# A change to a kernel

A Trainium2 kernel in raw Bass. Each change is traced through the code before it is run; then its result is given, and at the end why.

## The inputs

From the reference program:

~~~python
D_MODEL = 1024
BATCH = 1
SEQ = 1024
DEPTH = 1
D_MIX = D_MODEL
D_CONV = D_MIX // 2
CONV_GROUPS = 8
D_GLA = D_MIX - D_CONV
GLA_HEADS = 4
HEAD_V = D_GLA // GLA_HEADS
HEAD_K = HEAD_V // 2
D_GLA_K = GLA_HEADS * HEAD_K
GATE_RANK = 16
GATE_NORMALIZER = 16.0
CHUNK = 64
D_FF = 2816
CONV_WIDTH = 3
EPS = 1e-6
SPLIT_SIZES = (D_CONV, D_CONV, D_CONV,
               D_GLA_K, D_GLA_K, D_GLA, D_GLA,
               GATE_RANK, GATE_RANK)
D_IN = sum(SPLIT_SIZES)
N_MIXERS = 2
RMS_EPS = 1e-6
MLA_HEADS = 8
QK_NOPE_DIM = 128
QK_ROPE_DIM = 64
V_HEAD_DIM = 128
Q_LORA_RANK = 384
KV_LORA_RANK = 256
ROPE_THETA = 10000.0
Q_BLOCK = 128
MLA_WIDTH = MLA_HEADS * V_HEAD_DIM
MLA_QK_DIM = QK_NOPE_DIM + QK_ROPE_DIM
MLA_IN_WIDTH = Q_LORA_RANK + KV_LORA_RANK + QK_ROPE_DIM + MLA_WIDTH
HYENA_WIDTH = D_MODEL
HYENA_ORDER = 2
SHORT_CONV = 3
POS_EMB_DIM = 33
POS_BANDS = (POS_EMB_DIM - 1) // 2
FILTER_HIDDEN = 64
N_DIRS = 2
DECAY_TARGET = 1e-2
FAST_DECAY_PCT = 0.3
def setup_inputs(seed=0):
    out = dict(first_inputs(seed))
    for name, value in second_inputs(seed + 1).items():
        if name != "x":
            out[name + "_2"] = value
    return out
def setup_inputs(seed=0):
    import zlib
    import numpy as np
    out = dict(_drawn_inputs(seed))
    spreads = {}
    factors = {'gate_bias_fwd': 4.613,
     'gate_bias_bwd': 4.299,
     'l0_norm_2': 8.0,
     'l0_q_norm_2': 8.0,
     'l0_kv_norm_2': 8.0,
     'final_norm_2': 5.9}
    for name, (base, spread) in spreads.items():
        noise = np.random.default_rng([zlib.crc32(name.encode()), seed]).standard_normal(out[name].shape)
        drawn = base * np.exp(spread * noise) if base else spread * noise
        out[name] = jnp.asarray(drawn.astype(out[name].dtype))
    for name, factor in factors.items():
        out[name] = (out[name] * factor).astype(out[name].dtype)
    return out
~~~

## The kernel

This version passes the check below. Parts that the changes do not touch are left out, as marked.

~~~python
from contextlib import ExitStack
import concourse.bass as bass
from concourse import mybir
ACT = mybir.ActivationFunctionType
ALU = mybir.AluOpType
AX = mybir.AxisListType
F32 = mybir.dt.float32
F32R = mybir.dt.float32r
U8 = mybir.dt.uint8
P = 128
T = 1024
HT = 512
D = 1024
KT = D // P
# ... lines 15 to 17 left out
HEADS = 4
CH = 64
NCH = T // CH
DMA = 16
EPS = 1e-6
MH = 8
ROPE = 64
QR, KVR = 384, 256
# ... lines 26 to 31 left out
U_OUT = 25
U_FF = 33
U_LOOP = U_FF + 4
# ... lines 35 to 41 left out
C_HN = C_CN + CT
C_BIAS = C_HN + 1
# ... lines 44 to 47 left out
def block_kernel(nc, xT, w_units, cols, w_gate, cos_t, sin_t, ident_t, mask_t, outT):
    ctx = ExitStack()
    with ctx:
        def sem(name):
            return ctx.enter_context(nc.semaphore(name))
        def sb(name, shape, dt=F32):
            return ctx.enter_context(nc.sbuf_tensor(name, shape, dt))
# ... lines 55 to 60 left out
        gates = nc.dram_tensor("gates", (MH, P, T), F32, kind="Internal").ap()
        heads = nc.dram_tensor("heads", (MH, P, T), F32, kind="Internal").ap()
# ... lines 63 to 69 stand in the diff
        wl = sb("wl", [P, RING, 8, P], F32R)
        rstd = sb("rstd", [P, T])
        root = sb("root", [P, T])
        sq = sb("sq", [P, 2, T])
        stat = sb("stat", [P, 4, 4])
# ... lines 75 to 78 left out
        qd, kd, vt, _s, scf, scb, ty, qk1 = over(
            ("qd", [P, T], F32), ("kd", [P, T], F32), ("vt", [P, T], F32), ("pad1", [P, T], F32),
            ("scf", [P, HT], F32), ("scb", [P, HT], F32), ("ty", [P, T], F32), ("qk1", [P, 2, T], F32))
        yo, = over(("yo", [P, KT, T], F32))
# ... lines 83 to 87 left out
        ybh, ybl, qk0, ko, kot, vv, spv1 = over(
# ... lines 89 to 98 left out
        _y, _z, spv0, sc0, dec = over(
# ... lines 100 to 104 left out
        kph, kpl, cost, sint, cl, cq, acc = over(
            ("kph", [P, T], F32R), ("kpl", [P, T], F32R), ("cost", [P, T], F32), ("sint", [P, T], F32),
            ("cl", [P, CT, T], F32R), ("cq", [P, CT, T], F32), ("acc", [P, T], F32))
        _a, _b, knh, knl, rope, qhi = over(
            ("pad6", [P, 4, T], F32), ("pad7", [P, CT, T], F32), ("knh", [P, 2, T], F32R),
            ("knl", [P, 2, T], F32R), ("rope", [P, 2, HT], F32), ("qhi", [P, HT], F32R))
# ... lines 111 to 116 stand in the diff
            return psum[:, 2 * n:2 * n + 2, :].rearrange("p a b -> p (a b)")
        def head_parts(k):
# ... lines 119 to 128 left out
        unit_done = sem("unit_done")
        col_in, const_in, x_in = sem("col_in"), sem("const_in"), [sem(f"x_in{k}") for k in range(KT)]
        ones_set, m01_set, pad_set = sem("ones_set"), sem("m01_set"), sem("pad_set")
        mask_set = sem("mask_set")
        h_hi, h_lo, sq_ready, sq_used = sem("h_hi"), sem("h_lo"), sem("sq_ready"), sem("sq_used")
        root_ready, rstd_ready, evac = sem("root_ready"), sem("rstd_ready"), sem("evac")
        go_silu, spilled = sem("go_silu"), [sem(f"spilled{j}") for j in range(3)]
        gate_done, gate_fn, la_ready, cum_ready = sem("gate_done"), sem("gate_fn"), sem("la_ready"), sem("cum_ready")
        prod_ready, conv_mid, conv_sum = sem("prod_ready"), sem("conv_mid"), sem("conv_sum")
        ya_hi, ya_lo = sem("ya_hi"), sem("ya_lo")
        q_in, k_in, v_in, g_in = sem("q_in"), sem("k_in"), sem("v_in"), sem("g_in")
        exp_q, exp_k, to_last, exp_last = sem("exp_q"), sem("exp_k"), sem("to_last"), sem("exp_last")
        qi_ready, ki_ready, to_first = sem("qi_ready"), sem("ki_ready"), sem("to_first")
        kout_ready = sem("kout_ready")
        kt_done, vt_done, kot_ready, vv_ready = sem("kt_done"), sem("vt_done"), sem("kot_ready"), sem("vv_ready")
# ... lines 144 to 149 stand in the diff
        yo_zero, up_evac, tap_sum = sem("yo_zero"), sem("up_evac"), sem("tap_sum")
# ... lines 151 to 153 left out
        csq_ready, cacc_step, csum_done, c_root, c_rstd = sem("csq_ready"), sem("cacc_step"), sem("csum_done"), sem("c_root"), sem("c_rstd")
# ... lines 155 to 170 left out
        PIECES = (
            ((1, 0, "N1", 6), (2, 0, "R1", 7), (2, 1, "V0", 7), (3, 0, "V1", 6), (3, 1, "K0", 7), (4, 0, "V2", 6),
# ... lines 173 to 178 stand in the diff
            for j, (at, where, kind, bk) in enumerate(PIECES[par]):
                if (at, where) == (step, place) and not (last and par and kind in AHEAD):
                    before = max((k + 1 for k in range(j) if PIECES[par][k][3] == bk), default=bk - 7)
                    found.append((base + j, kind, bk, base + before))
            return found
        def first_banks(number):
# ... lines 185 to 189 left out
        def _(sync):
# ... lines 191 to 218 left out
            for h in range(1, HEADS):
                sync.wait_ge(o_norm, 3 * h)
# ... lines 221 to 225 left out
            for k in range(KT):
                sync.wait_ge(fin_half, k + 1)
                sync.dma_start(outT[k, :, 0:HT], y3[:, k, 0:HT]).then_inc(out_half, DMA)
            sync.wait_ge(out_half, KT * DMA)
# ... lines 230 to 236 stand in the diff
            pool.memset(chunks[0:CH, :, 0:1], 0.0).then_inc(m01_set, 1)
            pool.wait_ge(m01_set, 2)
            pool.memset(chunks[CH:P, :, CH - 1:CH], 0.0).then_inc(m01_set, 1)
            pool.wait_ge(m01_set, 3)
            def split(u, s, slot_, loaded, used):
                pool.wait_ge(w_loaded[s], loaded)
                if used is not None:
                    pool.wait_ge(unit_done, used)
                pool.tensor_tensor(wh[:, slot_], wstage[:, s], ones[:, :].unsqueeze(1).to_broadcast([P, 8, P]),
                                   ALU.mult).then_inc(w_high, 1)
# ... lines 247 to 261 left out
            for h in range(1, HEADS):
                c3 = cum[:, h, :].rearrange("p (n c) -> p n c", c=CH)
                ko3 = ko[:, :].rearrange("p (n c) -> p n c", c=CH)
                pool.wait_ge(cum_ready, 2 * h + 2)
                pool.wait_ge(kt_done, h)
                pool.wait_ge(*((w_split, U_OUT + RING) if h == 1 else (ki_ready, h)))
                for rows, last, signal in ((slice(0, CH), CH - 1, to_first), (slice(CH, P), 0, to_last)):
                    pool.tensor_tensor(ko3[rows], c3[rows, :, last:last + 1].to_broadcast([CH, NCH, CH]),
                                       c3[rows], ALU.subtract).then_inc(signal, 1)
                    pool.wait_ge(to_first, h)
                pool.wait_ge(k_in, 2 * DMA * (h + 1))
                pool.wait_ge(exp_last, h + 1)
                pool.tensor_tensor(ko[:, :], kd[:, :], ko[:, :], ALU.mult).then_inc(kout_ready, 1)
# ... lines 275 to 281 stand in the diff
            for u in range(U_OUT + RING, (U_OUT // 6 + 1) * 6):
                split_one(u)
            def add_tiles(n):
                for k in range(1, KT):
                    pool.wait_ge(sq_ready, n * KT + k + 1)
                    pool.tensor_tensor(root[:, :], root[:, :], sq[:, k % 2, :], ALU.add).then_inc(sq_used, 1)
# ... lines 288 to 303 left out
        def _(pe):
# ... lines 305 to 325 left out
            def sums(out, x, start=True, stop=True):
                for half in range(2):
                    t = slice(half * HT, half * HT + HT)
                    mm = pe.matmul(out[:, t], ones[:, :], x[:, t], start=start, stop=stop)
                return mm
# ... lines 331 to 382 left out
            def gla_scores(h, s):
                qi, ki = ((qk0, qk1)[h % 2][:, n, :] for n in range(2))
# ... lines 385 to 387 left out
                for n in range(4):
                    tok = slice((4 * s + n) * P, (4 * s + n + 1) * P)
                    for way in range(2):
                        rows = slice(CH * way, CH * way + CH)
                        mm = pe.matmul(bank(2 + way)[:, n * P:(n + 1) * P], ki[rows, tok], qi[rows, tok],
                                       start=True, stop=True)
                mm.then_inc(sc_done, 1)
            def gla_output(h):
# ... lines 396 to 402 stand in the diff
                    pe.matmul(slot(0)[:, tok], vv[:, h % 2, tok], sc[:, tok], start=n % 4 == 0, stop=False,
                              skip_group_check=True)
                    for c in (2 * n, 2 * n + 1):
                        tok = slice(c * CH, (c + 1) * CH)
                        mm = pe.matmul(slot(0)[:, tok], spv[:, c, :], qi[:, tok], start=False,
                                       stop=c % 8 == 7, skip_group_check=True)
# ... lines 409 to 415 stand in the diff
                pe.wait_ge(evac, m + 27)
# ... lines 417 to 423 stand in the diff
            for h in range(2):
                gla_turn(h)
# ... lines 426 to 436 left out
            pe.wait_ge(ya_lo, 4)
            pe.wait_ge(sc_masked, 2 * HEADS)
            out_unit(0, range(4))
            gla_norm(HEADS - 2)
# ... lines 441 to 447 stand in the diff
                out_unit(m)
            pe.wait_ge(w_split, U_FF)
            pe.wait_ge(evac, 27 + KT - 1)
            for half in range(2):
                t = slice(half * HT, half * HT + HT)
                for k, (x, xk) in enumerate(Y):
# ... lines 454 to 482 left out
            def ff_group(i, d, first):
                base = i * 12 + (U_LOOP + 6 * d)
# ... lines 485 to 599 left out
            def head_pair(pair, first, last):
                for par in range(2):
                    for n in range(8):
# ... lines 603 to 612 left out
                        elif not (first and par == 0):
# ... lines 614 to 620 stand in the diff
            with pe.Fori(1, 3) as pair:
# ... lines 622 to 671 left out
        def _(act):
            act.dma_start(col[:, :], cols).then_inc(col_in, DMA)
# ... lines 674 to 678 left out
            def high_and_square(src, gain, n, k):
                act.activation(hh[:, k, :], src, ACT.Copy, scale=col[:, gain + k:gain + k + 1]).then_inc(h_hi, 1)
# ... lines 681 to 698 stand in the diff
                    if j == 2:
# ... lines 700 to 702 left out
            with act.Fori(0, 4) as i:
                spills(i)
            act.wait_ge(rstd_ready, 1)
            for g in range(HEADS):
                z = sq[:, g % 2, :]
                act.wait_ge(evac, 14 + g)
                if g:
                    act.wait_ge(la_ready, g)
                act.activation(root[:, :], z, ACT.Abs).then_inc(gate_fn, 1)
                act.wait_ge(gate_fn, 3 * g + 1)
                act.activation(root[:, :], root[:, :], ACT.Exp, scale=-1.0).then_inc(gate_fn, 1)
                act.wait_ge(gate_fn, 3 * g + 2)
                act.activation(root[:, :], root[:, :], ACT.Ln, bias=1.0).then_inc(gate_fn, 1)
            for s in spilled:
                act.wait_ge(s, 4 * DMA)
            for way in range(2):
                rows = slice(CH * way, CH * way + CH)
                act.dma_start(kd[rows, :], mix[6 * P:6 * P + CH, :]).then_inc(k_in, DMA)
# ... lines 721 to 732 stand in the diff
                    act.wait_ge(state_step, 30 * (h - 1))
                last = cum[:, h, :].rearrange("p (n c) -> p n c", c=CH)
                act.activation(dec[0:CH, h % 2, :], last[0:CH, :, CH - 1], ACT.Exp, scale=1 / 16)
                act.activation(dec[CH:P, h % 2, :], last[CH:P, :, 0], ACT.Exp, scale=1 / 16)
                act.wait_ge(to_last, h + 1)
                act.activation(ko[:, :], ko[:, :], ACT.Exp, scale=1 / 16).then_inc(exp_last, 1)
            def decay_k(h):
                act.wait_ge(*((sc_done, 2 * (h - 1)) if h >= 2 else (unit_done, U_OUT)))
                act.activation((qk0, qk1)[h % 2][:, 1, :], cum[:, h, :], ACT.Exp, scale=-1 / 16).then_inc(exp_k, 1)
            def decay_q(h):
                act.wait_ge(*((o_done, h - 1) if h >= 2 else (unit_done, U_OUT)))
                act.activation((qk0, qk1)[h % 2][:, 0, :], cum[:, h, :], ACT.Exp, scale=1 / 16).then_inc(exp_q, 1)
            def turned_kv(h):
# ... lines 746 to 748 left out
                act.activation(kot[:, :], slot(2), ACT.Copy).then_inc(kot_ready, 1)
                act.wait_ge(vt_done, h + 1)
                act.activation(vv[:, h % 2, :], slot(3), ACT.Copy).then_inc(vv_ready, 1)
            def output_high(h):
# ... lines 753 to 761 stand in the diff
            for h in range(HEADS):
                if h + 2 < HEADS:
# ... lines 764 to 766 left out
                if h >= 2:
# ... lines 768 to 777 stand in the diff
            output_high(HEADS - 1)
            for k in range(2):
                act.dma_start(xr[:, k, :], xT[k]).then_inc(xr_in[k], DMA)
            def out_tile(m, b):
                act.wait_ge(unit_done, m + (U_OUT + 1))
                act.activation(yo[:, m, :], slot((b + 1) % 3), ACT.Copy)
# ... lines 784 to 790 stand in the diff
                t = slice(half * HT, half * HT + HT)
                act.wait_ge(*((unit_done, U_FF) if half else (half_done, 1)))
                act.activation(yo[:, KT - 1, t], bank(4 + half), ACT.Copy)
                if half == 0:
                    act.wait_ge(acc_step, KT - 2)
                act.activation(sq[:, 1, t], bank(4 + half), ACT.Square).then_inc(evac if half else half_tile, 1)
                half_roots(half, 6 + half, half + 1)
            def residual(n, gain, source, dest):
                for k in range(KT):
                    act.wait_ge(res_ready, (n - 1) * KT + k + 1)
                    act.dma_start(dest[k], yo[:, k, :]).then_inc(res_out, DMA)
                    if k + 2 < KT:
# ... lines 803 to 810 stand in the diff
                act.wait_ge(a_mul, p + 1)
                act.activation(ah[:, b, :], cc[:, 1, :], ACT.Copy).then_inc(a_hi, 1)
            ff_pair(0, 0)
            ff_pair(1, 1)
            def ff_group(i, d, first):
                for j in range(2):
                    if not first:
                        act.wait_ge(unit_done, i * 12 + (U_LOOP + 6 * d - 6 + 0))
# ... lines 819 to 842 left out
            act.activation(kph[:, :], root[:, :], ACT.Copy).then_inc(kp_hi, 1)
            for n in range(CT):
                act.wait_ge(evac, 39 + n)
                if n >= 2:
                    act.wait_ge(cacc_step, n - 1)
                act.activation(sq[:, n % 2, :], cq[:, n, :], ACT.Square).then_inc(csq_ready, 1)
            def gate_tile(m, r):
                act.wait_ge(evac, m + 44)
# ... lines 851 to 865 stand in the diff
                    g = int(kind[1])
                    act.wait_ge(qp_sum, pair * 4 + (2 * par + g + (3 if kind in AHEAD else 1)))
                    act.activation(qhi[:, :], rope[:, 0, :], ACT.Copy).then_inc(qp_hi, 1)
                    return
                act.wait_ge(piece_done, number + 1)
# ... lines 871 to 878 left out
            def normalise(pair, par, n):
                c = pair * 16 + (8 * par + n)
                act.wait_ge(s_inv, c + 1)
                act.activation(pp[:, n % 4, :], pp[:, n % 4, :], ACT.Copy,
                               scale=stat[:, n % 4, 3:4]).then_inc(p_ready, 1)
# ... lines 884 to 912 left out
            def head_pair(pair, first, last):
                for par in range(2):
                    before = (pair, 0) if par else (pair - 1, 1)
                    for n in range(8):
# ... lines 917 to 942 left out
                        if last and par and n >= 3:
                            if n == 3:
                                act.wait_ge(piece_done, 4 * PAIR)
# ... lines 946 to 953 stand in the diff
            head_pair(0, True, False)
            with act.Fori(1, 3) as pair:
# ... lines 956 to 971 left out
            for m in range(KT - 1):
# ... lines 973 to 976 left out
                act.activation(y3[:, m, :], y3[:, m, :], ACT.Copy,
                               scale=col[:, C_FIN + m:C_FIN + m + 1]).then_inc(y_scaled, 1)
            for half in range(2):
# ... lines 980 to 983 left out
                act.activation(y3[:, KT - 1, t], y3[:, KT - 1, t], ACT.Copy,
                               scale=col[:, C_FIN + KT - 1:C_FIN + KT]).then_inc(y_scaled, 1)
# ... lines 986 to 991 left out
        def _(dve):
# ... lines 993 to 1019 left out
            dve.wait_ge(unit_done, 1)
            scaled(lr[:, :], slot(0)[0:32, :], evac)
            dve.memset(prod[:, 0:1], 0.0)
            dve.memset(prod[:, T + 1:T + 2], 0.0).then_inc(pad_set, 1)
            def spills(i):
                for j in range(3):
                    dve.wait_ge(unit_done, i * 3 + (j + 2))
                    if not isinstance(i, int):
                        dve.wait_ge(spilled[j], i * DMA)
                    scaled(spill[:, j, :], slot((1 + j) % 3), evac)
# ... lines 1030 to 1041 stand in the diff
                dve.tensor_tensor_scan(cum[0:CH, g, :], m01[0:CH, :], z[0:CH, :], 0.0, ALU.mult,
                                       ALU.add).then_inc(cum_ready, 1)
# ... lines 1044 to 1050 stand in the diff
                dve.wait_ge(unit_done, j * 3 + (U_CONV + 2))
                scaled(prod[:, 1:T + 1], slot(0), evac)
                dve.wait_ge(evac, j * 3 + 19)
                dve.tensor_tensor(prod[:, 1:T + 1], prod[:, 1:T + 1], gc[:, :], ALU.mult).then_inc(prod_ready, 1)
                dve.wait_ge(prod_ready, j + 1)
                dve.wait_ge(conv_mid, j + 1)
                dve.scalar_tensor_tensor(conv[:, :], prod[:, 0:T], tap(0), conv[:, :], ALU.mult,
                                         ALU.add).then_inc(conv_sum, 1)
                dve.wait_ge(conv_sum, j * 3 + 1)
# ... lines 1060 to 1096 stand in the diff
                if h or s:
                    dve.wait_ge(sc_ready, 2 * h + s)
                dve.copy_predicated(scf[:, :], mask[:, 0, :], bank(2))
                dve.copy_predicated(scb[:, :], mask[:, 1, :], bank(3)).then_inc(sc_masked, 1)
                dve.wait_ge(sc_masked, 2 * h + s + 1)
                dve.tensor_tensor(sc[:, s * HT:(s + 1) * HT], scf[:, :], scb[:, :], ALU.add).then_inc(sc_ready, 1)
            def states(h):
                spv = (spv0, spv1)[h % 2]
# ... lines 1105 to 1107 left out
                for n in range(NCH - 1):
                    for way, rows, c, to in ((0, slice(0, CH), n, n + 1),
                                             (1, slice(CH, P), NCH - 1 - n, NCH - 2 - n)):
                        if n:
                            dve.wait_ge(state_step, 30 * h + 2 * (n - 1) + way + 1)
                        dve.scalar_tensor_tensor(spv[rows, to, :], spv[rows, c, :],
                                                 dec[rows, h % 2, c:c + 1], chunk_kv(c)[rows, :], ALU.mult,
                                                 ALU.add).then_inc(state_step, 1)
# ... lines 1116 to 1130 stand in the diff
            first_keys()
            head_scores(0)
            head_scores(1)
            for h in range(HEADS):
# ... lines 1135 to 1140 stand in the diff
                else:
                    dve.wait_ge(signal, count)
                    dve.tensor_tensor(out, out, src, ALU.add).then_inc(signal, 1)
            for m in range(KT - 1):
                dve.wait_ge(evac, 30 + m)
                add_squares(root[:, :], sq[:, m % 2, :], m, acc_step, m)
# ... lines 1147 to 1152 left out
            def residual(n, post, gain):
                for k in range(KT + 1):
                    if k < KT:
# ... lines 1156 to 1160 left out
                        dve.tensor_tensor(yo[:, k, :], yo[:, k, :], xr[:, k % 2, :],
                                          ALU.add).then_inc(res_ready, 1)
                    if k:
                        low_of(yo[:, k - 1, :], gain, n, k - 1)
            dve.wait_ge(half_rstd, 2)
            residual(1, C_POST, C_FPRE)
            inverse(2)
# ... lines 1168 to 1181 stand in the diff
                        between(0)
                    for n in (0, 2):
                        dve.wait_ge(tap_sum, p * 6 + (3 * s + n // 2 + 1))
                        dve.scalar_tensor_tensor(cc[:, s, :], uu[:, s, n:n + T], tap(s, n), cc[:, s, :], ALU.mult,
                                                 ALU.add).then_inc(tap_sum, 1)
                between(1)
                dve.wait_ge(tap_sum, p * 6 + 6)
                dve.wait_ge(act_silu, p + 1)
                dve.tensor_tensor(cc[:, 1, :], cc[:, 1, :], cc[:, 0, :], ALU.mult).then_inc(a_mul, 1)
                between(2)
# ... lines 1192 to 1199 stand in the diff
                else:
                    dve.wait_ge(unit_done, base + 2)
                dve.tensor_tensor(yo[:, m, :], yo[:, m, :], slot(2 + m % 2), ALU.add).then_inc(down_evac, 1)
            def ff_group(i, d):
                base = i * 12 + (U_LOOP + 6 * d)
# ... lines 1205 to 1262 left out
            def gate_tile(m):
                dve.wait_ge(unit_done, U_L0 + 7 + m)
                if m >= 3:
                    dve.wait_ge(gate_out[m % 3], DMA * (m // 3))
                scaled(gspill[:, m % 3, :], slot(L0_SLOTS[6 + m]), evac)
# ... lines 1268 to 1270 left out
            for n in range(2):
                dve.wait_ge(c_root, n + 1)
                inv = (acc, root)[n][:, :]
# ... lines 1274 to 1287 left out
            def piece(number, kind, bk, out_before, pair, par):
                half = int(kind[1])
                if kind[0] == "R":
# ... lines 1291 to 1297 left out
                    dve.scalar_tensor_tensor(qps[:, half, :], f32(qhi[:, :]), col[:, C_LOW:C_LOW + 1],
                                             rope[:, 0, :], ALU.mult, ALU.add).then_inc(qp_lo, 1)
                    return
                if kind[0] == "K":
                    part = slice(half * HT, half * HT + HT)
                    out, high = knl[:, 1 - par, part], knh[:, 1 - par, part]
                elif kind[0] == "N":
                    out, high = qnl[:, half, :], qnh[:, half, :]
                else:
                    out, high = (x[:, 2 * half:2 * half + 2, :].rearrange("p a b -> p (a b)") for x in (vl, vh))
# ... lines 1308 to 1314 stand in the diff
            def maxima(pair, par, n):
                c = pair * 16 + (8 * par + n)
# ... lines 1317 to 1319 left out
                dve.tensor_scalar(stat[:, n % 4, 1:2], stat[:, n % 4, 0:1], -SOFT, None,
                                  ALU.mult).then_inc(s_bias, 1)
# ... lines 1322 to 1335 left out
            def head_pair(pair, first, last):
                for par in range(2):
                    before = (pair, 0) if par else (pair - 1, 1)
                    for n in range(8):
# ... lines 1340 to 1348 left out
                        elif not (first and par == 0):
# ... lines 1350 to 1352 left out
                        inverse_sum(pair, par, n)
                        if last and par and n >= 3:
# ... lines 1355 to 1361 stand in the diff
                head_pair(pair, False, False)
            head_pair(3, False, True)
# ... lines 1364 to 1454 left out
def _tables(np):
    inv = (1.0 / (np.float32(10000.0) ** (np.arange(0, ROPE, 2, dtype=np.float32) / np.float32(ROPE)))).astype(np.float32)
# ... lines 1457 to 1485 left out
~~~

## The check

Each version is built for the chip and then run in the instruction-level simulator with its race detector on. The run must end, and the outputs must be finite and agree with the reference within bounds. A version can fail by a data race, a semaphore race, a deadlock, NaN or inf, wrong values, a read of memory that it has not written, or a refusal by the build. The simulator fills memory that was never written with NaN and refuses most reads of bytes that still belong to an earlier tile. The race detector takes semaphore waits and drains, with what follows from them, as order. Queue order serves between TensorE's matmuls and transposes, except in the row-tile case below; on another engine it does not order a compute instruction's write after an earlier compute instruction's read, whatever the distance. It also counts as data races, when nothing orders them, two engines on one PSUM bank and 32-partition quadrant, reads included; two matmuls from different row tiles of one tiling mode into one bank and quadrant; and two Pool instructions in which different Q7 cores both read or both write the same 16 partitions, the cores being counted from each operand's start partition. A wait on an engine's compute instruction covers its earlier compute instructions. Most reads of SBUF or PSUM bytes last written under another tensor's name are refused, padding included.

## Change 1, to the kernel above

~~~diff
--- before.py
+++ after.py
@@ -63,7 +63,7 @@
         col = sb("col", [P, NC])
         idn = sb("idn", [P, P])
         ones = sb("ones", [P, P])
-        epsc = sb("epsc", [P, 1])
+        epsc = sb("epsc", [P, 2])
         mask = sb("mask", [P, 2, HT], U8)
         wstage = sb("wstage", [P, STG, 8, P])
         wh = sb("wh", [P, RING, 8, P], F32R)
@@ -111,6 +111,7 @@
         sb("region3", [P, 15 * T + 8])
         psum = ctx.enter_context(nc.psum_tensor("psum", [P, 8, HT], F32))
         tys = (ty, rstd)
+        roots = (root, root, root, kot)
         def bank(n):
             return psum[:, n, :]
         def slot(n):
@@ -144,6 +145,7 @@
         kv_done, state_step, sc_done, sc_masked = sem("kv_done"), sem("state_step"), sem("sc_done"), sem("sc_masked")
         sc_ready, o_done, osq_ready, osum_done = sem("sc_ready"), sem("o_done"), sem("osq_ready"), sem("osum_done")
         oroot, o_norm, yb_hi, yb_lo = sem("oroot"), sem("o_norm"), sem("yb_hi"), sem("yb_lo")
+        yb_last = sem("yb_last")
         acc_step, half_sum, half_root, half_rstd = sem("acc_step"), sem("half_sum"), sem("half_root"), sem("half_rstd")
         half_tile, norm_sum = sem("half_tile"), sem("norm_sum")
         xr_in, res_scaled, res_ready, res_out = [sem("xr_in0"), sem("xr_in1")], sem("res_scaled"), sem("res_ready"), sem("res_out")
@@ -173,6 +175,7 @@
              (4, 1, "K1", 7), (5, 0, "V3", 6), (5, 1, "N0", 7), (6, 0, "R0", 7)),
             ((1, 0, "N1", 6), (2, 0, "R1", 7), (3, 0, "K0", 6), (4, 0, "K1", 7), (5, 0, "N0", 6), (6, 0, "R0", 7)))
         AHEAD = ("K0", "K1", "N0", "R0")
+        FIRST = ("K0", "R0", "K1", "N0")
         PAIR = len(PIECES[0]) + len(PIECES[1])
         def pieces(pair, par, step, place, last):
             base, found = pair * PAIR + (len(AHEAD) + len(PIECES[0]) * par), []
@@ -230,7 +233,8 @@
         @block.gpsimd
         def _(pool):
             pool.memset(ones[:, :], 1.0)
-            pool.memset(epsc[:, :], EPS).then_inc(ones_set, 1)
+            pool.memset(epsc[:, 1:2], EPS * CH)
+            pool.memset(epsc[:, 0:1], EPS).then_inc(ones_set, 1)
             pool.memset(m01[:, :], 1.0).then_inc(m01_set, 1)
             pool.wait_ge(m01_set, 1)
             chunks = m01[:, :].rearrange("p (n c) -> p n c", c=CH)
@@ -275,7 +279,10 @@
                 ki = (qk0, qk1)[h % 2][:, 1, :]
                 pool.wait_ge(exp_k, h + 1)
                 pool.tensor_tensor(ki, kd[:, :], ki, ALU.mult).then_inc(ki_ready, 1)
-            for h in range(HEADS):
+            pool.wait_ge(q_in, 2 * DMA * HEADS)
+            pool.wait_ge(exp_q, HEADS)
+            pool.tensor_tensor(qk1[:, 0, :], qd[:, :], qk1[:, 0, :], ALU.mult).then_inc(qi_ready, 1)
+            for h in range(HEADS - 1):
                 pool.wait_ge(yb_hi, h + 1)
                 pool.tensor_tensor(ybl[:, h, :], tys[h % 2][:, :], ybh[:, h, :].bitcast(F32),
                                    ALU.subtract).then_inc(yb_lo, 1)
@@ -396,7 +403,9 @@
                 qi, sc, spv = (qk0, qk1)[h % 2][:, 0, :], (sc0, sq[:, 1, :])[h % 2], (spv0, spv1)[h % 2]
                 pe.wait_ge(sc_ready, 2 * h + 2)
                 pe.wait_ge(state_step, 30 * (h + 1))
-                if h:
+                if h == HEADS - 1:
+                    pe.wait_ge(osq_ready, h)
+                elif h:
                     pe.wait_ge(oroot, h)
                 for n in range(TT):
                     tok = slice(n * P, (n + 1) * P)
@@ -409,7 +418,9 @@
                 mm.then_inc(o_done, 1)
             def gla_norm(h):
                 pe.wait_ge(osq_ready, h + 1)
-                sums(slot(0), sq[:, 0, :]).then_inc(osum_done, 1)
+                if h == HEADS - 2:
+                    pe.wait_ge(state_step, 30 * HEADS)
+                sums(slot(3 if h == HEADS - 2 else 0), sq[:, 0, :]).then_inc(osum_done, 1)
             Y = [((yah, yal), k) for k in range(4)] + [((ybh, ybl), k) for k in range(4)]
             def out_unit(m, ks=range(KT)):
                 pe.wait_ge(w_split, m + (U_OUT + 1))
@@ -417,7 +428,7 @@
                 for k in ks:
                     x, xk = Y[k]
                     if m < 2 and k >= 4:
-                        pe.wait_ge(yb_lo, k - 3)
+                        pe.wait_ge(*((yb_lo, k - 3) if k < KT - 1 else (yb_last, 1)))
                     mm = products(slot((m + 1) % 3), (U_OUT + m) % RING, k, x, xk, k == 0, k == KT - 1)
                 if ks[-1] == KT - 1:
                     mm.then_inc(unit_done, 1)
@@ -441,7 +452,7 @@
             gla_output(HEADS - 1)
             out_unit(1, range(4))
             gla_norm(HEADS - 1)
-            for ks in (range(4, KT - 1), [KT - 1]):
+            for ks in ([4, 5], [6], [7]):
                 for m in range(2):
                     out_unit(m, ks)
             for m in range(2, KT - 1):
@@ -614,7 +625,7 @@
                             turn(*before, n + 6)
                         for todo_piece in pieces(pair, par, n, 1, last):
                             piece(*todo_piece, pair, par)
-            for number, kind in enumerate(AHEAD):
+            for number, kind in enumerate(FIRST):
                 piece(number, kind, *first_banks(number), -1, 1)
             pe.wait_ge(evac, 51)
             head_pair(0, True, False)
@@ -681,18 +692,18 @@
                 if k >= 3:
                     act.wait_ge(sq_used, n * (KT - 1) + k - 2)
                 act.activation(sq[:, k % 2, :] if k else root[:, :], src, ACT.Square).then_inc(sq_ready, 1)
-            def take_root(out, src, count, done, signal):
-                act.activation(out, src, ACT.Sqrt, bias=epsc[:, :], scale=1.0 / count).then_inc(signal, 1)
+            def take_root(out, src, count, eps, signal):
+                act.activation(out, src, ACT.Sqrt, bias=epsc[:, eps:eps + 1], scale=1.0 / count).then_inc(signal, 1)
             def half_roots(half, n, count):
                 act.wait_ge(half_sum, count)
-                take_root(root[:, half * HT:half * HT + HT], bank(n), D, None, half_root)
+                take_root(root[:, half * HT:half * HT + HT], bank(n), D, 0, half_root)
             act.wait_ge(col_in, DMA)
             for k in range(KT):
                 act.wait_ge(x_in[k], DMA)
                 high_and_square(xin[:, k, :], C_PRE, 0, k)
             act.wait_ge(norm_sum, 1)
             act.wait_ge(ones_set, 1)
-            take_root(root[:, :], slot(3), D, None, root_ready)
+            take_root(root[:, :], slot(3), D, 0, root_ready)
             def spills(i):
                 for j in range(3):
                     act.wait_ge(evac, i * 3 + (j + 2))
@@ -721,12 +732,17 @@
                 act.dma_start(qd[rows, :], mix[0:CH, :]).then_inc(q_in, DMA)
             act.dma_start(vt[:, :], mix[P:2 * P, :]).then_inc(v_in, DMA)
             act.dma_start(sgo[:, :], mix[2 * P:3 * P, :]).then_inc(g_in, DMA)
-            with act.Fori(0, 4) as j:
+            def centre_tap(j):
                 act.wait_ge(prod_ready, j + 1)
                 act.activation(conv[:, :], prod[:, 1:T + 1], ACT.Copy,
                                scale=col[:, bass.ds(j * 3 + (C_CA + 1), 1)]).then_inc(conv_mid, 1)
+            def conv_high(j):
                 act.wait_ge(conv_sum, j * 3 + 3)
                 act.activation(yah[:, j, :], conv[:, :], ACT.Copy).then_inc(ya_hi, 1)
+            with act.Fori(0, 3) as j:
+                centre_tap(j)
+                conv_high(j)
+            centre_tap(3)
             def decay_last(h):
                 act.wait_ge(cum_ready, 2 * h + 2)
                 if h >= 2:
@@ -753,9 +769,13 @@
                 act.wait_ge(o_norm, 3 * h + 3)
                 act.activation(ybh[:, h, :], tys[h % 2][:, :], ACT.Copy).then_inc(yb_hi, 1)
             for h in range(2):
+                if h:
+                    act.wait_ge(ya_lo, 4)
                 decay_last(h)
                 decay_k(h)
                 decay_q(h)
+                if h == 0:
+                    conv_high(3)
                 turned_kv(h)
             decay_last(2)
             decay_k(2)
@@ -768,10 +788,12 @@
                     act.wait_ge(yb_lo, h - 1)
                 act.activation(tys[h % 2][:, :], slot(0), ACT.Copy)
                 act.activation(sq[:, 0, :], slot(0), ACT.Square).then_inc(osq_ready, 1)
+                act.wait_ge(osum_done, h + 1)
+                if 0 < h < HEADS - 1:
+                    act.wait_ge(o_norm, 3 * h - 1)
+                take_root(roots[h][:, :], slot(3 if h == HEADS - 2 else 0), P, 1, oroot)
                 if h:
                     output_high(h - 1)
-                act.wait_ge(osum_done, h + 1)
-                take_root(root[:, :], slot(0), P, None, oroot)
                 if h + 3 < HEADS:
                     decay_last(h + 3)
                     decay_k(h + 3)
@@ -784,7 +806,7 @@
                 if not isinstance(m, int) or m >= 2:
                     act.wait_ge(acc_step, m - 1)
                 act.activation(sq[:, b % 2, :], slot((b + 1) % 3), ACT.Square).then_inc(evac, 1)
-            act.wait_ge(yb_lo, HEADS)
+            act.wait_ge(yb_last, 1)
             for m in range(KT - 1):
                 out_tile(m, m)
             for half in range(2):
@@ -803,8 +825,14 @@
                         act.dma_start(xr[:, k % 2, :], source[k + 2]).then_inc(xr_in[k % 2], DMA)
                     high_and_square(yo[:, k, :], gain, n, k)
                 act.wait_ge(norm_sum, n + 1)
-                take_root(root[:, :], slot(3), D, None, root_ready)
+                take_root(root[:, :], slot(3), D, 0, root_ready)
             residual(1, C_FPRE, xT, resid1)
+            act.wait_ge(h_lo, 2 * KT)
+            act.wait_ge(res_out, KT * DMA)
+            for k in range(KT):
+                act.activation(yo[:, k, :].rearrange("p (a b) -> p a b", b=P),
+                               ones[:, :].unsqueeze(1).to_broadcast([P, KT, P]), ACT.Copy,
+                               scale=0.0).then_inc(yo_zero, 1)
             def ff_pair(p, b):
                 act.wait_ge(tap_sum, p * 6 + 3)
                 act.activation(cc[:, 0, :], cc[:, 0, :], ACT.Silu).then_inc(act_silu, 1)
@@ -851,15 +879,19 @@
                 act.activation(gspill[:, r, :], gspill[:, r, :], ACT.Silu).then_inc(gate_silu, 1)
                 act.wait_ge(gate_silu, m + 1)
                 act.dma_start(gates[m], gspill[:, r, :]).then_inc(gate_out[r], DMA)
+            gate_tile(0, 0)
+            gate_tile(1, 1)
             for n in range(2):
                 act.wait_ge(csum_done, n + 1)
-                take_root((acc, root)[n][:, :], slot(3), (QR, KVR)[n], None, c_root)
+                take_root((acc, root)[n][:, :], slot(3), (QR, KVR)[n], 0, c_root)
                 for k in (range(QT), range(QT, CT))[n]:
                     act.wait_ge(c_norm, k + 1)
                     if k == 0:
                         act.wait_ge(res_out, 2 * KT * DMA)
                     act.activation(ch[:, k, :], cq[:, k, :], ACT.Copy).then_inc(c_hi, 1)
-            for m in range(KT):
+                if n == 0:
+                    gate_tile(2, 2)
+            for m in range(3, KT):
                 gate_tile(m, m % 3)
             def piece(number, kind, bk, out_before, pair, par):
                 if kind[0] == "R":
@@ -946,8 +978,8 @@
                             if n >= 4:
                                 load_head(n - 2)
                             head_high(n - 3)
-            for number, kind in enumerate(AHEAD):
-                if kind == "N0":
+            for number, kind in enumerate(FIRST):
+                if kind == "R0":
                     for j, gate_stored in enumerate(gate_out):
                         act.wait_ge(gate_stored, (3, 3, 2)[j] * DMA)
                 piece(number, kind, *first_banks(number), -1, 1)
@@ -1030,12 +1062,19 @@
             spills(0)
             with dve.Fori(1, 4) as i:
                 spills(i)
+            def biased(g):
+                dve.wait_ge(gate_done, g + 1)
+                if g >= 2:
+                    dve.wait_ge(cum_ready, 2 * g - 2)
+                dve.tensor_scalar(sq[:, g % 2, :], slot((13 + g) % 3), col[:, C_BIAS + g:C_BIAS + g + 1], None,
+                                  ALU.add).then_inc(evac, 1)
             dve.wait_ge(m01_set, 3)
             for g in range(HEADS):
                 z = sq[:, g % 2, :]
-                dve.wait_ge(gate_done, g + 1)
-                dve.tensor_scalar(z, slot((13 + g) % 3), col[:, C_BIAS + g:C_BIAS + g + 1], None,
-                                  ALU.add).then_inc(evac, 1)
+                if g == 0:
+                    biased(0)
+                if g + 1 < HEADS:
+                    biased(g + 1)
                 dve.wait_ge(gate_fn, 3 * g + 3)
                 dve.scalar_tensor_tensor(z, z, 0.0, root[:, :], ALU.min, ALU.subtract).then_inc(la_ready, 1)
                 dve.wait_ge(la_ready, g + 1)
@@ -1044,7 +1083,7 @@
                 dve.tensor_tensor_scan(cum[CH:P, g, ::-1], m01[CH:P, ::-1], z[CH:P, ::-1], 0.0, ALU.mult,
                                        ALU.add).then_inc(cum_ready, 1)
             dve.wait_ge(pad_set, 1)
-            with dve.Fori(0, 4) as j:
+            def convolved(j):
                 tap = lambda n: col[:, bass.ds(j * 3 + (C_CA + n), 1)]
                 dve.wait_ge(unit_done, j * 3 + (U_CONV + 1))
                 scaled(gc[:, :], slot(2), evac)
@@ -1060,37 +1099,48 @@
                 dve.scalar_tensor_tensor(conv[:, :], prod[:, 2:T + 2], tap(2), conv[:, :], ALU.mult,
                                          ALU.add).then_inc(conv_sum, 1)
                 dve.wait_ge(unit_done, j * 3 + (U_CONV + 3))
+            def gated_conv(j):
                 scaled(gb[:, :], slot(1), evac)
                 dve.wait_ge(evac, j * 3 + 20)
                 dve.wait_ge(conv_sum, j * 3 + 2)
                 dve.tensor_tensor(conv[:, :], conv[:, :], gb[:, :], ALU.mult).then_inc(conv_sum, 1)
+            def conv_low(j):
                 dve.wait_ge(ya_hi, j + 1)
                 dve.tensor_tensor(yal[:, j, :], conv[:, :], f32(yah[:, j, :]), ALU.subtract).then_inc(ya_lo, 1)
-            dve.memset(scf[:, :], 0.0)
-            dve.memset(scb[:, :], 0.0)
-            dve.wait_ge(unit_done, U_OUT)
-            for spv in (spv0, spv1):
-                dve.memset(spv[0:CH, 0, :], 0.0)
-                ins = dve.memset(spv[CH:P, NCH - 1, :], 0.0)
-            ins.then_inc(pad_set, 1)
-            dve.wait_ge(pad_set, 2)
+            with dve.Fori(0, 3) as j:
+                convolved(j)
+                gated_conv(j)
+                conv_low(j)
+            convolved(3)
             def queries(h):
                 qi = (qk0, qk1)[h % 2][:, 0, :]
                 dve.wait_ge(q_in, 2 * DMA * (h + 1))
                 dve.wait_ge(exp_q, h + 1)
-                dve.scalar_tensor_tensor(qi, qd[:, :], CH ** -0.5, qi, ALU.mult, ALU.mult).then_inc(qi_ready, 1)
+                dve.tensor_tensor(qi, qd[:, :], qi, ALU.mult).then_inc(qi_ready, 1)
             def first_keys():
                 c3 = cum[:, 0, :].rearrange("p (n c) -> p n c", c=CH)
                 ko3 = ko[:, :].rearrange("p (n c) -> p n c", c=CH)
+                dve.wait_ge(unit_done, U_OUT)
                 for rows, last in ((slice(0, CH), CH - 1), (slice(CH, P), 0)):
                     ins = dve.tensor_tensor(ko3[rows], c3[rows, :, last:last + 1].to_broadcast([CH, NCH, CH]),
                                             c3[rows], ALU.subtract)
                 ins.then_inc(to_last, 1)
+                gated_conv(3)
                 dve.wait_ge(k_in, 2 * DMA)
                 dve.wait_ge(exp_last, 1)
                 dve.tensor_tensor(ko[:, :], kd[:, :], ko[:, :], ALU.mult).then_inc(kout_ready, 1)
                 dve.wait_ge(exp_k, 1)
                 dve.tensor_tensor(qk0[:, 1, :], kd[:, :], qk0[:, 1, :], ALU.mult).then_inc(ki_ready, 1)
+                queries(0)
+                conv_low(3)
+                dve.wait_ge(ya_lo, 4)
+                dve.memset(scf[:, :], 0.0)
+                dve.memset(scb[:, :], 0.0)
+                for spv in (spv0, spv1):
+                    dve.memset(spv[0:CH, 0, :], 0.0)
+                    ins = dve.memset(spv[CH:P, NCH - 1, :], 0.0)
+                ins.then_inc(pad_set, 1)
+                dve.wait_ge(pad_set, 2)
             def masked(h, s):
                 sc = (sc0, sq[:, 1, :])[h % 2]
                 dve.wait_ge(sc_done, 2 * h + s + 1)
@@ -1116,15 +1166,17 @@
             def head_norm(h):
                 out = tys[h % 2][:, :]
                 dve.wait_ge(oroot, h + 1)
-                dve.reciprocal(root[:, :], root[:, :]).then_inc(o_norm, 1)
+                inv = roots[h][:, :]
+                dve.reciprocal(inv, inv).then_inc(o_norm, 1)
                 dve.wait_ge(o_norm, 3 * h + 1)
-                dve.tensor_tensor(out, out, root[:, :], ALU.mult).then_inc(o_norm, 1)
+                dve.tensor_tensor(out, out, inv, ALU.mult).then_inc(o_norm, 1)
                 dve.wait_ge(o_norm, 3 * h + 2)
                 dve.wait_ge(g_in, DMA * (h + 1))
                 dve.scalar_tensor_tensor(out, out, col[:, C_HN:C_HN + 1], sgo[:, :], ALU.mult,
                                          ALU.mult).then_inc(o_norm, 1)
             def head_scores(h):
-                queries(h)
+                if 0 < h < HEADS - 1:
+                    queries(h)
                 masked(h, 0)
                 states(h)
                 masked(h, 1)
@@ -1135,6 +1187,9 @@
                 if h + 2 < HEADS:
                     head_scores(h + 2)
                 head_norm(h)
+            dve.wait_ge(yb_hi, HEADS)
+            dve.tensor_tensor(ybl[:, HEADS - 1, :], tys[(HEADS - 1) % 2][:, :], f32(ybh[:, HEADS - 1, :]),
+                              ALU.subtract).then_inc(yb_last, 1)
             def add_squares(out, src, m, signal, count):
                 if m == 0:
                     dve.tensor_copy(out, src).then_inc(signal, 1)
@@ -1168,14 +1223,14 @@
             dve.memset(uu[:, :, 0:1], 0.0)
             dve.memset(uu[:, :, T + 1:T + 2], 0.0).then_inc(pad_set, 1)
             dve.wait_ge(pad_set, 3)
-            dve.wait_ge(res_out, KT * DMA)
-            dve.memset(yo[:, :, :], 0.0).then_inc(yo_zero, 1)
-            dve.wait_ge(yo_zero, 1)
-            def ff_pair(p, b, base, between, first=0):
+            def ff_pair(p, b, base, between, first=0, together=False):
                 tap = lambda s, n: col[:, bass.ds(p * 6 + (C_CF + 3 * s + n), 1)]
-                for s in range(2):
+                def projected(s):
                     dve.wait_ge(unit_done, base + (s + 1))
                     scaled(uu[:, s, 1:T + 1], slot(first + s), up_evac)
+                for s in range(2):
+                    for now in ((0, 1) if s == 0 else ()) if together else (s,):
+                        projected(now)
                     dve.wait_ge(up_evac, p * 2 + (s + 1))
                     dve.tensor_scalar(cc[:, s, :], uu[:, s, 1:T + 1], tap(s, 1), None, ALU.mult).then_inc(tap_sum, 1)
                     if s:
@@ -1192,8 +1247,9 @@
                 dve.wait_ge(a_hi, p + 1)
                 dve.tensor_tensor(al[:, b, :], cc[:, 1, :], f32(ah[:, b, :]), ALU.subtract).then_inc(a_lo, 1)
             nothing = lambda m: None
-            ff_pair(0, 0, U_FF, nothing)
+            ff_pair(0, 0, U_FF, nothing, 0, True)
             ff_pair(1, 1, U_FF + 2, nothing, 2)
+            dve.wait_ge(yo_zero, KT)
             def down(base, groups, m):
                 if m < KT - 1:
                     dve.wait_ge(down_done, groups * 7 + (m + 1))
@@ -1308,7 +1364,7 @@
                 low(out, bank(bk), high, plain(number, pair, par, kind), piece_hi, piece_out)
             def plain(number, pair, par, kind):
                 if isinstance(pair, int) and pair < 0:
-                    return number + 1
+                    return {"K0": 1, "K1": 2, "N0": 3}[kind]
                 order = [p[2] for p in PIECES[par]]
                 here = sum(k[0] != "R" for k in order[:order.index(kind) + 1])
                 return pair * 12 + (3 + 8 * par + here)
@@ -1355,7 +1411,7 @@
                             head_low(n - 3)
             def head_low(k):
                 low(head_parts(k)[1], sq[:, k % 2, :], head_parts(k)[0], k + 1, oh_ready, ol_ready)
-            for number, kind in enumerate(AHEAD):
+            for number, kind in enumerate(FIRST):
                 piece(number, kind, *first_banks(number), -1, 1)
             head_pair(0, True, False)
             with dve.Fori(1, 3) as pair:
~~~

### Trace

1. Hunks in diff order:
 - `epsc` grows to 2 columns, `roots` ends in `kot`, and `yb_last` and `FIRST` are new.
 - Pool: two `epsc` memsets, a fourth-head query product, `yb_lo` only three times.
 - PE: `gla_output(3)` waits `osq_ready`. `gla_norm(2)` goes to slot 3 (banks 6, 7). Y tile 7 waits `yb_last`.
 - PE: out units 0 and 1 take k in the order 4,5 / 6 / 7, and the first pieces follow `FIRST`.
 - ACT: `take_root` takes an eps column, convolution turn 3 is peeled, and `take_root` precedes `output_high`.
 - ACT: `yo` is zeroed here, gate tiles move, and the gate-store wait moves to R0.
 - DVE: `biased` runs one gate ahead, convolution turn 3 is split, and the query scale is dropped.
 - DVE: memsets move, `ybl[3]` and `yb_last` arrive, the `yo` memset goes, `together` is added, and `plain` is remapped.

2. Values. Do queries without `CH ** -0.5` alter the result? Both scores and state outputs are linear in q, so o is 8 times larger and its mean square 64 times. Column 1 holds `EPS * CH` = 64 eps. The root is sqrt(64(v+eps)) = 8 sqrt(v+eps), and the quotient is unchanged. Other roots use column 0. Pool's `ones_set` increment sits on the last memset, and a wait on it covers the earlier ones. Exact up to rounding.

3. `biased`. At g=0 it fills `sq[:,0]` and `sq[:,1]`, giving evac 14 and 15. At g=1 `biased(2)` waits `cum_ready` 2, so both scans of head 0 have left `sq[:,0]`. ACT's Abs read is behind `gate_fn` 3, which DVE already met. At g=2 `biased(3)` waits 4. ACT still waits evac 14+g and `la_ready` g before reusing `root`. The counts end at 17, so the convolution's 18, 19, 20 stay right. The PE gate units are left out.

4. Convolution turn 3. DVE: `convolved(3)`, the ko differences with `to_last` 1, then `gated_conv(3)` with evac 29 and `conv_sum` 12. Next come kout (`exp_last` 1), ki (`exp_k` 1), `queries(0)` (`exp_q` 1) and `conv_low(3)` (`ya_hi` 4). ACT: `centre_tap(3)`, `decay_last(0)` (`to_last` 1), `decay_k(0)`, `decay_q(0)`, `conv_high(3)` (`conv_sum` 12). Each wait is met by an earlier item of the other list, so there is no cycle. Overwriting `conv` at turn j is behind `prod_ready` j+1, which follows `conv_low(j-1)`.

5. Live ranges. ACT now writes `dec`, `ko`, `qk0` while DVE may still hold `prod`, `conv` or `gb`, and `turned_kv(0)` writes `kot` and `vv` perhaps before `conv_low(3)` reads `conv`. Do these share bytes? The placements of `prod`, `conv`, `gc`, `gb` and the offset of `dec` are left out. What is printed: the memsets of `scf`, `scb`, `spv0`, `spv1` wait `ya_lo` 4, and `decay_last(1)`, before the first write of `qk1`, waits it too. No overlap is shown; this remains a residual risk.

6. Bank 2/3 reuse. `gated_conv(3)` reads slot 1 (banks 2, 3). DVE issues it before kout, `ki_ready` 1 and `qi_ready` 1, and a wait on the later instruction covers it. The score waits themselves are left out. The transposed k needs kout, so slot 2 is also free by then.

7. Shared `ki_ready`, `qi_ready`. Pool's head-1 ki needs `exp_k` 2. ACT gives that after `ya_lo` 4, and DVE gives `ya_lo` 4 after `ki_ready` 1: ordered. Pool's query increment waits `q_in` 128, which needs head 3's load into `qd`. That load has to follow `queries(2)`, though the sync wait is left out. It also waits `exp_q` 4, so ACT has finished the exponent. The operands are SBUF fp32, legal on Pool. The new product is issued before any `yb_lo`. ACT first needs `yb_lo` 1 at h=2, and `decay_q(3)`'s place is in unprinted lines, with h+2 < HEADS ending at h=1. No cycle appears in what is printed.

8. Roots. Take h=1: ACT waits `osum_done` 2 and `o_norm` 2, and `head_norm(0)`'s multiply is the last reader of `root`. At h=2 it waits 5, the multiply of head 1. At h=3 the destination is `kot`. PE's kv read of `kot` for head 3 precedes the matmul that gives `osum_done` 4, so the write is safe. `kot` was already written [P,T] under that name, and `reciprocal(inv, inv)` reads ACT's new bytes after `oroot` 4. DVE's `add_squares` write to `root` comes after DVE's wait `o_norm` 8, past the last read.

9. Slot 3 for head 2. PE waits `state_step` 120, so DVE has finished all kv reads. `gla_output(3)` overwrites slot 0 after `osq_ready` 3, and in ACT's order both the copy and the square are then complete. The root reads slot 3, so `oroot` 3 is no longer needed. `gla_norm(3)` uses slot 0 after `osq_ready` 4. `out_unit(2)` rewrites slot 0: does it pass ACT's root read? Tile 7 needed `yb_last` 1, from `yb_hi` 4, from `o_norm` 12, from `oroot` 4. Closed.

10. `ty` under `yo[:,5]`. ACT now waits `yb_last` and no longer `yb_lo` 4. Pool's read of `ty` for head 2 is `yb_lo` 3. `out_unit(0,[6])` waits it, and `out_tile` waits `unit_done` after that matmul. Head 3 lives in `rstd`, read by DVE before `yb_last`. ACT's write of `rstd` at h=3 is behind `yb_lo` 2. Later half roots follow `yb_last`, so DVE's rewrite of `rstd` is ordered.

11. `yo` zero. Readers include the stores (`res_out` 128), DVE low parts (`h_lo` 16) and ACT's own copies and squares. The copies and squares are covered by `norm_sum` 2, which needs Pool's sums of all squares. `yo[:,k]` views as [P,8,128] and `ones` broadcasts to [P,8,128], a legal ACT input. `scale=0.0` gives exact 0. Eight increments meet `wait_ge(yo_zero, KT)` before the first `down`. ACT's waits do not depend on `ff_pair`, so there is no deadlock.

12. `together`. For s=0 the inner tuple is (0,1) and for s=1 it is (), so `up_evac` reaches 2 once each. The reads wait 1 and 2, and slots 0 and 1 are distinct.

13. Gate tiles. ACT waits evac 44, 45 before `csum_done` 1. DVE's and PE's ordering of those units is partly left out. DVE's `gate_tile` code stands before its `c_root` loop, and tiles 0 to 2 need no `gate_out`. `gate_silu` still counts in order. No cycle is visible.

14. `FIRST`. Numbers 0 to 3 become K0, R0, K1, N0. Plain ranks are 1, 2, 3 as ACT increments `piece_hi`. R0 waits `qp_sum` -4+2+0+3 = 1. All three engines share the order. Could R0's outputs hit gates still being stored? `qps` follows `qhi` on ACT, after the moved store waits. `rope` is written by DVE before that, at 11T to 12T of its region. The printed sibling layout `kph`...`acc` ends at 11T, and the place of `gspill` is left out, so no overlap is shown.

15. Weighing. No printed line yields a fault. The riskiest new access is `kot` as head 3's root, closed by `act.wait_ge(osum_done, h + 1)`. Next is slot 3, closed by `pe.wait_ge(state_step, 30 * HEADS)`. The leftover risk is a race in the unprinted overlays of `dec`, `kot` or `rope`. The forecast is that the version passes.

Verdict before the run: it passes the check (chance of passing: 77 in 100).

### Result

The version passed the check.

## Why change 1 passed

A near version failed with a semaphore race:

~~~text
SemaphoreRace: DVE (I-8470) increments semaphore 166:yb_lo from 3 to 4 and is not ordered after PE (I-1559)'s wait for it >= 3, which can be met by Pool (I-325) (incremented it to 3) and also by this update: on hardware the wait may pass after either.
~~~

From that version to this one:

~~~diff
--- before.py
+++ after.py
@@ -146,4 +146,5 @@
         sc_ready, o_done, osq_ready, osum_done = sem("sc_ready"), sem("o_done"), sem("osq_ready"), sem("osum_done")
         oroot, o_norm, yb_hi, yb_lo = sem("oroot"), sem("o_norm"), sem("yb_hi"), sem("yb_lo")
+        yb_last = sem("yb_last")
         acc_step, half_sum, half_root, half_rstd = sem("acc_step"), sem("half_sum"), sem("half_root"), sem("half_rstd")
         half_tile, norm_sum = sem("half_tile"), sem("norm_sum")
@@ -428,5 +429,5 @@
                     x, xk = Y[k]
                     if m < 2 and k >= 4:
-                        pe.wait_ge(yb_lo, k - 3)
+                        pe.wait_ge(*((yb_lo, k - 3) if k < KT - 1 else (yb_last, 1)))
                     mm = products(slot((m + 1) % 3), (U_OUT + m) % RING, k, x, xk, k == 0, k == KT - 1)
                 if ks[-1] == KT - 1:
@@ -806,5 +807,5 @@
                     act.wait_ge(acc_step, m - 1)
                 act.activation(sq[:, b % 2, :], slot((b + 1) % 3), ACT.Square).then_inc(evac, 1)
-            act.wait_ge(yb_lo, HEADS)
+            act.wait_ge(yb_last, 1)
             for m in range(KT - 1):
                 out_tile(m, m)
@@ -1189,5 +1190,5 @@
             dve.wait_ge(yb_hi, HEADS)
             dve.tensor_tensor(ybl[:, HEADS - 1, :], tys[(HEADS - 1) % 2][:, :], f32(ybh[:, HEADS - 1, :]),
-                              ALU.subtract).then_inc(yb_lo, 1)
+                              ALU.subtract).then_inc(yb_last, 1)
             def add_squares(out, src, m, signal, count):
                 if m == 0:
~~~

The easiest place to break was the low part of the last head's output. Pool still makes `ybl` for heads 0 to 2, each with `yb_lo`, while DVE now makes head 3's. DVE's line waits `dve.wait_ge(yb_hi, HEADS)`, an ACT signal. Among the printed waits nothing holds it behind Pool's third subtraction: ACT itself waits only for `yb_lo` 2 at h = 3.

In the near version DVE incremented `yb_lo` too. Pool's third increment could come late, so PE's wait for 3 could be met by two Pool increments and DVE's. The message names that wait (>= 3), Pool's increment to 3 and DVE's to 4. PE would then read `ybl[:, 2, :]` for k = 6 before Pool had written it.

The passing version gives DVE's result its own semaphore. DVE's `.then_inc(yb_last, 1)` leaves `yb_lo` with Pool as its only incrementer, up to 3, and `pe.wait_ge(*((yb_lo, k - 3) if k < KT - 1 else (yb_last, 1)))` waits for each part on its own producer's semaphore. ACT's wait before the out tiles moves to `yb_last` as well. The deciding rule comes from the message: a wait must not be reachable through an increment that is ordered neither after it nor after the increments that it counts.

The trace in hindsight. The forecast was right. Step 10 came nearest, tracing `yb_lo` 3 and `yb_last`, but it never asked what one shared semaphore would do, so the main risk was closed only in effect.

Step 14 is false in "at 11T to 12T" and "ends at 11T". `QR, KVR = 384, 256` gives five 128-row tiles, so `CT` is 5. `rope` follows 4 + 5 + 2 + 2 tiles and lies at 13T to 14T, over `cq`'s last tile; the layout through `acc` ends at 15T.

Steps 5, 6, 7, 13 and 14 rested partly on left-out lines. The pass settles their doubts for the simulator only; the chip was not run.

To carry over. When one of several producers of a counted semaphore moves to another engine, check, for every wait for a lower count, that its increment is ordered after that wait or after the increments that the wait counts; if it is ordered after neither, a semaphore of its own, as here, keeps the counts unambiguous.
